# A change to a kernel

A Trainium2 kernel in raw Bass. Each change is traced through the code before it is run; then its result is given, and at the end why.

## The inputs

From the reference program:

~~~python
D_MODEL = 1024
BATCH = 1
SEQ = 256
DEPTH = 1
CHUNK = 64
GMLP_BLOCK = 128
GMLP_GROUPS = 4
GMLP_WIDTH = D_MODEL
GMLP_GROUP_DIM = GMLP_WIDTH // GMLP_GROUPS
SB_HEADS = 16
SB_HEAD_DIM = 64
SB_WIDTH = SB_HEADS * SB_HEAD_DIM
SB_QBLOCK = 128
D_FF = 2816
N_BRANCHES = 2
D_IN = 2 * GMLP_WIDTH + 3 * SB_WIDTH + N_BRANCHES * D_MODEL
EPS = 1e-6
DEPTH_2 = 2
N_HEADS = 16
HEAD_DIM = D_MODEL // N_HEADS
D_FF_2 = 4 * D_MODEL
N_A_LAYERS = DEPTH_2 // 2
N_B_LAYERS = DEPTH_2 - N_A_LAYERS
MOBA_BLOCK = 256
MOBA_TOPK = 3
MOBA_Q_CHUNK = 16
FOX_Q_BLOCK = 128
RMS_EPS = 1e-6
NEG_INF = -1e30
_drawn_inputs = setup_inputs
def setup_inputs(seed=0):
    out = dict(first_inputs(seed))
    for name, value in second_inputs(seed + 1).items():
        if name != "x":
            out[name + "_2"] = value
    return out
def setup_inputs(seed=0):
    import zlib
    import numpy as np
    out = dict(_drawn_inputs(seed))
    spreads = {}
    factors = {'b_gate': 5.164,
     'gmlp_ln_g': 4.17,
     'gmlp_ln_b': 3.738,
     'ff2_norm': 2.975,
     'attn_norm_2': 8.0,
     'kv_norm_2': 8.0,
     'mlp_norm_2': 3.553,
     'final_norm_2': 2.854}
    for name, (base, spread) in spreads.items():
        noise = np.random.default_rng([zlib.crc32(name.encode()), seed]).standard_normal(out[name].shape)
        drawn = base * np.exp(spread * noise) if base else spread * noise
        out[name] = __import__('jax').numpy.asarray(drawn.astype(out[name].dtype))
    for name, factor in factors.items():
        out[name] = (out[name] * factor).astype(out[name].dtype)
    return out
~~~

## The kernel

This version passes the check below. Parts that the changes do not touch are left out, as marked.

~~~python
from contextlib import ExitStack
import numpy as np
import concourse.bass as bass
from concourse import mybir
from concourse.alu_op_type import AluOpType as ALU
ACT = mybir.ActivationFunctionType
F32 = mybir.dt.float32
F32R = mybir.dt.float32r
BF16 = mybir.dt.bfloat16
I32 = mybir.dt.int32
AX_X = mybir.AxisListType.X
ds = bass.ds
P = 128
D = 1024
KT = D // P
TOK = 2
S = TOK * P
HEADS = 16
DH = 64
PAIRS = HEADS // 2
FF = 2816
FFC = 256
MLPC = 512
N_FF = FF // FFC
# ... lines 25 to 33 left out
WIDE = 1024
AHEAD = 4
# ... lines 36 to 42 stand in the diff
    return {"up_done": 3 * n, "g_done": 4 * n, "nrm_done": 2 * n, "act_done": n, "h_done": n, "ht_hi": n, "ht_lo": n,
            "diag_done": 1, "rbc_ready": 1, "rbc_done": 1, "x_done": 4, "units": RING * n}
def mlp_sems(n):
    return {"up_done": 3 * n, "g_done": 4 * n, "h_done": 2 * n, "ht_hi": 2 * n, "ht_lo": 2 * n, "x_done": 4,
            "units": RING * n}
def att_sems(extra):
    return {"diag_done": 1, "rbc_ready": 1, "rbc_done": 1, "vall_done": 4, "v_done": PAIRS, "qt_done": PAIRS,
            "kt_done": PAIRS, "z_ready": HEADS, "r_ready": HEADS, "w_done": HEADS, "y_ready": PAIRS,
            "y_hi": PAIRS, "y_lo": PAIRS, "units": RING + 2 * PAIRS, **extra}
STICK = {"abs_done": HEADS, "exp_done": HEADS, "ln_done": HEADS, "sp_done": HEADS, "spm_done": HEADS,
# ... lines 53 to 69 stand in the diff
]
def begins():
    now, at = {}, {}
    for name, adds in PHASES:
        at[name] = dict(now)
# ... lines 75 to 80 left out
def at(phase, key):
    return AT[phase].get(key, 0)
# ... lines 83 to 103 left out
def two_blocks(nc, x_in, ff1_norm, ff1_w_gate, ff1_w_up, ff1_w_down, mix_norm, w_in, b_gate, gmlp_ln_g,
# ... lines 105 to 108 left out
    with ctx:
# ... lines 110 to 117 left out
        side = sb("side", [P, TOK, D])
# ... lines 119 to 130 left out
        ident = sb("ident", [P, P])
# ... lines 132 to 135 left out
        gain_rows = sb("gain_rows", [P, P])
# ... lines 137 to 175 left out
        bank = [ctx.enter_context(nc.psum_tensor(f"bank{n}", [P, 512], F32)) for n in range(8)]
        up_bank, t_bank = bank[4:8], bank[6:8]
        q_bank, k_bank, rbc_bank = bank[0], bank[1], bank[4]
        def y_bank(phase, pr):
            return bank[4] if phase == "stick" and pr == PAIRS - 1 else bank[3]
# ... lines 181 to 187 stand in the diff
            "qt_done", "kt_done", "v_done", "z_ready", "r_ready",
# ... lines 189 to 198 left out
        qkv_moba = [tiles(moba_w_qkv_2[0])[:, :, n * D:(n + 1) * D] for n in range(3)]
        kv = tiles(w_kv_2)
# ... lines 201 to 208 stand in the diff
            return (ht_hi, ht_lo) if m % 2 == 0 else (yt_hi, yt_lo)
# ... lines 210 to 215 left out
        def _(sp):
            def room(c, i):
                sp.wait_ge(s["lo_ready"], RING + c - RAW + 1 + RING * i)
            def send(c, i, dst, src):
                sp.dma_start(dst, src).then_inc(landed[c % RAW], 16)
            def slot(c, k, w):
                return raw[:, c % RAW, 0:w].rearrange("p (k n) -> p k n", k=k)
            def small_loads():
                rows = [mix_norm[0:1], ff2_norm[0:1], attn_norm_2[0:1], attn_norm_2[1:2],
                        mlp_norm_2[0:1], mlp_norm_2[1:2], kv_norm_2.rearrange("(a n) -> a n", a=1)]
                for n, g in enumerate(rows):
                    sp.dma_start(gain_rows[8 * n + 8:8 * n + 16, :], g.rearrange("a (k p) -> (a k) p", p=P))\
                        .then_inc(s["rows_in"], 16)
                sp.dma_start(gain_rows[64:68, :], gmlp_b_s[0]).then_inc(s["rows_in"], 16)
# ... lines 230 to 236 stand in the diff
                    c, i = c + RING * i, 0
                    for j in range(4):
                        room(c + j, i)
# ... lines 240 to 245 stand in the diff
                        room(c + j, i)
                        send(c + j, i, slot(c + j, 1, 512),
                             wd[:, ds(2 * chunk + j % 2, 1), (j // 2) * 512:(j // 2) * 512 + 512])
                gate_up(b, 0, 0)
                if after_first:
                    after_first()
                for i in range(0, N_FF - 1):
                    gate_up(b + 4, i, i + 1)
                    down(b + 8, i, i)
                down(b + RING * N_FF - 4, 0, N_FF - 1)
            def mlp_units(phase, w_up, w_down):
                b = at(phase, "units")
                wu, wd = tiles(w_up), tiles(w_down)
                def up(c, i, chunk):
                    c, i = c + RING * i, 0
                    for j in range(4):
                        room(c + j, i)
                        send(c + j, i, slot(c + j, 2, 1024), wu[:, 2 * j:2 * j + 2, ds(chunk * MLPC, MLPC)])
# ... lines 264 to 274 left out
            def side_load(n):
                if 2 <= n < 6:
                    tok, half = divmod(n - 2, 2)
                    sp.dma_start(gates[:, tok, half * D:(half + 1) * D],
                                 b_gate[:, half * D:(half + 1) * D].broadcast_to([P, D])).then_inc(s["gate_in"], 16)
                if n == 6:
                    sp.dma_start(row_gain[:], final_norm.rearrange("(a n) -> a n", a=1).broadcast_to([P, D]))\
                        .then_inc(s["gain_in2"], 16)
            def norm_rows():
                sp.wait_ge(s["sp_done"], HEADS)
                sp.wait_ge(s["r_ready"], HEADS)
                for row, dst in zip((gmlp_ln_g, gmlp_ln_b), ln_rows):
                    sp.dma_start(dst, row.rearrange("a g c -> a (g c)").broadcast_to([P, D])).then_inc(s["blk1_in"], 16)
# ... lines 288 to 305 left out
            def proj_units(phase, w, col):
                b, n = at(phase, "units"), dict(PHASES)[phase]["units"] // RING
                def body(i, first):
                    for e in range(2):
                        for j in range(4):
                            c = b + RING * i + 4 * e + j
                            room(c, 0)
                            if n > 1 and e == 0 and j == 0:
                                sp.sem_inc(s["sp_turns"], 1)
# ... lines 315 to 322 left out
            def out_units(phase, w):
                for n, (e, j) in enumerate(OUT_ORDER):
# ... lines 325 to 332 stand in the diff
            proj_units("branch_b", wbb, lambda i: 0)
            proj_units("branch_a", wba, lambda i: 0)
            proj_units("w_out", wout, lambda i: 0)
            ff_units("ff2", ff2_w_gate, ff2_w_up, ff2_w_down)
# ... lines 337 to 342 left out
            for tok in range(TOK):
                sp.wait_ge(s["second_out"], tok + 1)
                sp.dma_start(out[0, tok * P:(tok + 1) * P, 512:D], side[:, tok, 512:D]).then_inc(s["stored"], 16)
            sp.wait_ge(s["stored"], 32 * TOK)
        @block.gpsimd
        def _(pool):
            count = {"n": 0}
            def const(ins, name="const_done"):
# ... lines 351 to 357 stand in the diff
                                     pattern=[[-1, P]], channel_multiplier=1))
# ... lines 359 to 435 left out
            pool.wait_ge(s["x_done"], at("turn_ff2", "x_done"))
# ... lines 437 to 450 left out
            pool.wait_ge(s["x_done"], at("stat_moba", "x_done"))
# ... lines 452 to 458 left out
            gate_row(1)
# ... lines 460 to 466 stand in the diff
                if c >= UNITS:
# ... lines 468 to 471 left out
                act.activation(w_hi[:, c % RING, 0:w], raw[:, c % RAW, 0:w], ACT.Copy).then_inc(s["hi_ready"], 1)
            def stat(phase, ready=None):
                if ready is None:
                    act.preload_act_table_set("sqrt_and_others")
                for tok in range(TOK):
                    if ready is None:
                        act.wait_ge(s["x_done"], at(phase, "x_done"))
                    elif tok == 0:
                        ready()
                    act.activation(work[2][:].rearrange("p a b -> p (a b)"), x[:, tok, :], ACT.Square,
                                   scale=1.0 / 32.0, accum_out=ms[:, tok:tok + 1]).then_inc(s["ms_done"], 1)
                    act.wait_ge(s["ms_done"], at(phase, "ms_done") + tok + 1)
                    act.activation(rms[:, tok:tok + 1], ms[:, tok:tok + 1], ACT.Sqrt, bias=eps[:])\
                        .then_inc(s["rms_done"], 1)
            def inverse_root(phase, dst=rstd):
                act.wait_ge(s["x_done"], at(phase, "x_done"))
                for tok in range(TOK):
                    act.activation(work[2][:].rearrange("p a b -> p (a b)"), x[:, tok, :], ACT.Square,
                                   scale=1.0 / 32.0, accum_out=ms[:, tok:tok + 1]).then_inc(s["ms_done"], 1)
                    act.wait_ge(s["ms_done"], at(phase, "ms_done") + tok + 1)
                act.activation(rms[:], ms[:], ACT.Ln, bias=eps[:]).then_inc(s["rms_done"], 1)
# ... lines 493 to 506 stand in the diff
                def chunk(c, m, before=lambda: None):
                    hi(c + 4)
                    hi(c + 5)
                    before()
                    hi(c + 6)
                    hi(c + 7)
                    if gated:
                        if m == 0:
                            act.wait_ge(s["rbc_ready"], at(phase, "rbc_ready") + 1)
                            act.activation(rbc[:], bank[7][:, 0:S], ACT.Copy).then_inc(s["rbc_done"], 1)
                        act.wait_ge(s["nrm_done"], at(phase, "nrm_done") + 2 * m + 1)
                        act.activation(work[2][:, 0, :], work[1][:, 0, :], ACT.Silu).then_inc(s["act_done"], 1)
                    if m < n - 1:
                        hi(c + 8)
                        hi(c + 9)
                    if m > 1:
                        consumed(act, c + 3 - RING)
                    for t in range(parts):
                        act.wait_ge(s["h_done"], at(phase, "h_done") + parts * m + t + 1)
                        src = work[2][:, 1, :] if gated else work[1][:, t, :]
                        act.activation(flat(h_buffers(m)[0][:, 2 * t:2 * t + 2, :]), src, ACT.Copy)\
                            .then_inc(s["ht_hi"], 1)
                    for u in range(10 if m < n - 1 else 8, 12):
                        hi(c + u)
                chunk(b, 0, stats)
                for m in range(1, n):
                    chunk(b + RING * m, m)
            def attention(phase, soft, turn_b, stats):
# ... lines 535 to 537 left out
                def values(e):
                    consumed(act, b + 6 * e + 3)
                    for tok in range(TOK):
                        act.activation(side[:, tok, e * 512:(e + 1) * 512], bank[6 * e + tok][:], ACT.Copy,
                                       scale=rstd[:, tok:tok + 1]).then_inc(s["vall_done"], 1)
                def first_part(pr, e):
                    for h in range(2):
                        if soft:
                            act.wait_ge(s["sm_done"], own + 2 * pr + h + 1)
                            for t, cols in ((0, slice(0, P)), (1, slice(P, 3 * P))):
                                ins = act.activation(work[1][:, h, cols], work[0][:, h, cols], ACT.Exp,
                                                     scale=-1.0, bias=mx[:, h, t:t + 1],
# ... lines 550 to 564 left out
                def second_part(pr, e):
                    if pr:
                        act.wait_ge(s["y_ready"], at(phase, "y_ready") + pr)
                    for h in range(2):
                        act.wait_ge(s["r_ready"], hp + 2 * pr + h + 1)
                        src = t_bank[h] if soft else bank[4 + 2 * e + h]
# ... lines 571 to 667 left out
            def gelu(m, e, c, i):
                for tok in range(TOK):
                    consumed(act, c, i)
                    act.activation(a_uv[:, tok, ds(m * 512, 512)], bank[2 * e + tok][:], ACT.Gelu,
                                   scale=rstd[:, tok:tok + 1])\
# ... lines 673 to 686 left out
            act.wait_ge(s["gain_cols"], 1)
            for u in range(AHEAD):
# ... lines 689 to 695 stand in the diff
                      lambda: inverse_root("stat_mix"))
# ... lines 697 to 718 left out
            act.wait_ge(s["gain_prod"], 1)
# ... lines 720 to 730 left out
            act.activation(wf_hi[:], wf[:], ACT.Copy).then_inc(s["wf_hi_done"], 1)
# ... lines 732 to 738 left out
            for tok in range(TOK):
                act.wait_ge(s["x_done"], at("mlp1", "x_done") + tok + 1)
# ... lines 741 to 746 left out
            for tok in range(TOK):
                act.wait_ge(s["x_done"], at("mlp1", "x_done") + 2 + tok + 1)
# ... lines 749 to 758 left out
                act.dma_start(out[0, tok * P:(tok + 1) * P, first], side[:, tok, first]).then_inc(s["stored"], 16)
        @block.vector
        def _(dve):
            def lo(c, i=0):
                c, i = c + RING * i, 0
                if c >= UNITS:
                    return
                w = UNIT[c][0]
                dve.wait_ge(s["hi_ready"], c + 1 + RING * i)
                dve.tensor_tensor(w_lo[:, c % RING, 0:w], raw[:, c % RAW, 0:w],
                                  w_hi[:, c % RING, 0:w].bitcast(F32), ALU.subtract).then_inc(s["lo_ready"], 1)
            def root(phase, dst=rstd):
                for tok in range(TOK):
                    dve.wait_ge(s["rms_done"], at(phase, "rms_done") + tok + 1)
                    dve.reciprocal(dst[:, tok:tok + 1], rms[:, tok:tok + 1]).then_inc(s["rstd_done"], 1)
            def scaled(tok):
                dve.scalar_tensor_tensor(x[:, tok, :], x[:, tok, :], rstd_f[:, tok:tok + 1], row_gain[:],
                                         ALU.mult, ALU.mult).then_inc(s["x_done"], 1)
            def final(phase):
                for tok in range(TOK):
                    dve.wait_ge(s["rms_done"], at(phase, "rms_done") + tok + 1)
                    dve.reciprocal(rstd_f[:, tok:tok + 1], rms[:, tok:tok + 1]).then_inc(s["rstd_done"], 1)
# ... lines 781 to 792 stand in the diff
                            else:
# ... lines 794 to 800 stand in the diff
                    lo(c + 5)
                    before()
# ... lines 803 to 833 left out
                    for t in range(1 if gated else 2):
                        dve.wait_ge(s["ht_hi"], at(phase, "ht_hi") + (m if gated else 2 * m + t) + 1)
                        high, low = (flat(v[:, 2 * t:2 * t + 2, :]) for v in h_buffers(m))
                        dve.tensor_tensor(low, work[2][:, 1, :] if gated else work[1][:, t, :],
                                          high.bitcast(F32), ALU.subtract)\
# ... lines 839 to 845 stand in the diff
            def diagonal(phase):
                dve.wait_ge(s["rstd_done"], at(phase, "rstd_done"))
                for tok in range(TOK):
                    ins = dve.tensor_scalar(diag[:, tok, :], ident[:], rstd[:, tok:tok + 1], None, ALU.mult)
# ... lines 850 to 854 left out
            def add_half(phase, scale, half, last_unit):
                consumed(dve, last_unit)
                first = 2 * half if phase in ("ff1", "ff2", "mlp0", "mlp1") else 4 * half
                for tok in range(TOK):
                    v = x[:, tok, half * 512:(half + 1) * 512]
                    by = rstd_sq[:, tok:tok + 1] if scale is None else scale
                    dve.scalar_tensor_tensor(v, bank[first + tok][:], by, v, ALU.mult, ALU.add)\
                        .then_inc(s["x_done"], 1)
# ... lines 863 to 869 left out
            def attention(phase, kind, turn_b, stats):
# ... lines 871 to 877 left out
                def k_evac(c, e, src=k_bank):
                    consumed(dve, c + 1)
                    dve.tensor_tensor(kt[:, e, :], src[:, 0:S], rbc[:], ALU.mult).then_inc(s["kt_done"], 1)
# ... lines 881 to 962 left out
                if kind != "fox":
                    lo(b + 11)
# ... lines 965 to 973 stand in the diff
                first_part(PAIRS - 1)
                if kind == "stick":
# ... lines 976 to 1007 left out
            def gated(phase, half):
                def evac(m, e, c, i):
                    for tok in range(TOK):
# ... lines 1011 to 1015 left out
                        else:
# ... lines 1017 to 1019 left out
                            dve.tensor_tensor(v, v, t, ALU.add).then_inc(s["m_done"], 1)
                return evac
            def w_o(phase, between):
                b = at(phase, "units")
                for u in (5, 6):
                    lo(b + u)
                add_half(phase, 1.0, 0, b + 4)
# ... lines 1027 to 1036 stand in the diff
            dve.wait_ge(s["gain_cols"], 1)
            for u in range(AHEAD):
                turned("turn_ff1", u // 2, [(xt_lo, xt_hi, 0)], (u % 2,))
                lo(u)
            def first_stats():
                root("stat_ff1")
                diagonal("ff1")
            def small_copies():
                dve.wait_ge(s["gain_ready"], 2)
                dve.tensor_copy(gain[:, 8:76], bank[4][:, 8:76]).then_inc(s["gain_cols"], 1)
                dve.wait_ge(s["ws_ready"], 1)
                w3 = bank[5][:].rearrange("p (g t) -> p g t", g=GROUPS)
                dve.memset(wst[CHUNK:P, :, 0:CHUNK], 0.0)
                dve.tensor_copy(wst[0:CHUNK, :, :], w3[0:CHUNK, :, :])
# ... lines 1051 to 1057 stand in the diff
            chunks("a_in")
            for n in range(TOK * GROUPS):
# ... lines 1060 to 1068 left out
            dve.wait_ge(s["blk1_in"], 32)
# ... lines 1070 to 1116 left out
            turned("turn_m", 1, [(yt_lo, yt_hi, None)])
            for u in (5, 6, 7):
                lo(b + u)
            add_half("w_out", 1.0, 0, b + 3)
# ... lines 1121 to 1129 stand in the diff
                diagonal("ff2")
            ffn("ff2", N_FF, ff2_stats)
            ffn_end("ff2", 0.5, lambda: turned("turn_moba", 0, [(xt_lo, xt_hi, 10)]))
            def two_roots():
                dve.wait_ge(s["gain_in2"], 16)
# ... lines 1135 to 1161 left out
            for tok in range(TOK):
# ... lines 1163 to 1167 left out
                dve.scalar_tensor_tensor(v, bank[2 + tok][:], rstd_sq[:, tok:tok + 1], v, ALU.mult, ALU.add)\
                    .then_inc(s["x_done"], 1)
                dve.wait_ge(s["x_done"], at("mlp1", "x_done") + 2 + tok + 1)
# ... lines 1171 to 1179 left out
        def _(pe):
# ... lines 1181 to 1189 left out
                return [buf[:, k, cols] for buf in pairs]
# ... lines 1191 to 1209 stand in the diff
                        hooks[j]()
# ... lines 1211 to 1214 left out
                    for k in (2 * j, 2 * j + 1):
                        for tok in range(TOK):
                            ins = three(banks[tok][:], part(src, k, tok_cols(tok)), [v[:, k % 2, :] for v in w],
# ... lines 1218 to 1224 stand in the diff
                for tok in range(TOK):
                    ins = pe.matmul(dst[:, tok * P:(tok + 1) * P], ones[:], diag[:, tok, :], start=True, stop=True)
                ins.then_inc(s["rbc_ready"], 1)
            def ffn(phase, turn_phase, n, start, end, third=lambda: None, opening=lambda: None):
                b, gated = at(phase, "units"), phase in ("ff1", "ff2")
                tiles_in = 2 if gated else 4
                parts = 1 if gated else 2
                def up(c, m, first_wait=None, hooks={}):
                    for j in range(4):
                        if j in hooks:
                            hooks[j]()
                        if m == 0 and j < 3:
                            pe.wait_ge(s["hi_ready"], c + j + 1)
                        else:
                            ready(c + j)
                        if first_wait:
                            first_wait(j)
                        w_h, w_l = slot(c + j, 2, 1024)
                        def high(q):
                            if j == 0 and m == 1 and q == 3 and gated:
                                pe.wait_ge(s["rbc_done"], at(phase, "rbc_done") + 1)
                            if j == 0 and m > 1:
                                pe.wait_ge(s["g_done"], at(phase, "g_done") + 4 * (m - 1) + q + 1)
                            for k in (2 * j, 2 * j + 1):
                                ins = pe.matmul(up_banks(m)[q][:], w_h[:, k % 2, q * P:(q + 1) * P],
                                                flat(xt[:, k, :, :]), start=k == 0, stop=False,
                                                skip_group_check=True)
                            return ins
                        def low(q):
                            for k in (2 * j, 2 * j + 1):
                                ins = pe.matmul(up_banks(m)[q][:, 0:S], w_l[:, k % 2, q * P:(q + 1) * P],
                                                xt_hi[:, k, :], start=False, stop=k == KT - 1,
                                                skip_group_check=True)
                            return ins
                        if j < 3:
                            for q in range(4):
                                ins = high(q)
                            if m == 0:
                                ready(c + j)
                            for q in range(4):
                                ins = low(q)
                        else:
                            for q in range(4):
                                ins = high(q) if q % 2 == 0 else low(q)
                                ins = low(q) if q % 2 == 0 else high(q)
                                if q < 3:
                                    ins.then_inc(s["up_done"], 1)
                        ins.then_inc(s["used"], 1)
                def last_down(c, m):
# ... lines 1274 to 1282 left out
                    for j in range(2):
                        ready(c + j)
                        if j == 0:
                            pe.wait_ge(s["ht_lo"], at(phase, "ht_lo") + parts * (m + 1))
# ... lines 1287 to 1293 left out
                def down(c, m, last):
                    for j in range(4):
# ... lines 1296 to 1298 left out
                        if j == 0:
                            pe.wait_ge(s["ht_lo"], at(phase, "ht_lo") + parts * (m + 1))
                        half, n_k = j // 2, tiles_in // 2
                        w = slot(c + j, n_k, n_k * 512)
                        for k in range(n_k):
                            row = (j % 2) * n_k + k
                            for tok in range(TOK):
                                ins = three(bank[2 * half + tok][:], part(h_buffers(m), row, tok_cols(tok)),
# ... lines 1307 to 1313 stand in the diff
                    if m == 0:
                        opening()
                    up(b + RING * m + 4, m + 1)
# ... lines 1317 to 1323 left out
            def attention(phase, kind, turn_phase, turn_b, fill):
                b = at(phase, "units")
                hp = at(phase, "z_ready")
                sets = 2 if kind == "fox" else 1
# ... lines 1328 to 1331 left out
                def project(c, n, half, banks=(q_bank, k_bank)):
                    if half == 0:
                        ready(c + n)
                    dst, src = banks[n], (xq, xkv)[n]
# ... lines 1336 to 1365 left out
                def middle(pr, e):
                    if kind != "stick" and pr:
                        pe.wait_ge(s["w_done"], hp + 2 * pr)
                    for h in range(2):
                        if kind == "stick":
                            pe.wait_ge(s["spm_done"], at(phase, "spm_done") + 2 * pr + h + 1)
                            z, sp = z_bank(e, h), work[1]
# ... lines 1373 to 1411 left out
                rows_times(b, 0, bank[0:2], xkv, first_wait=stationary(turn_phase, sets), hooks={1: turn_b})
# ... lines 1413 to 1438 left out
                def first_scores():
                    if kind == "fox":
                        pe.wait_ge(s["cn_done"], 1)
                    scores(0, 0)
# ... lines 1443 to 1448 stand in the diff
                    gate_sums()
# ... lines 1450 to 1480 left out
            def chunk(phase, c, i, m, e, src, first_wait=None, hooks={}, bank_wait=False):
# ... lines 1482 to 1484 left out
                rows_times(c, i, bank[first:first + 2], src, first_wait=first_wait, hooks=hooks)
# ... lines 1486 to 1500 left out
            def rest_of_outputs(phase, next_turn):
                for n in (4, 5, 6):
                    out_unit(phase, n)
                turn_x(next_turn, 0, phase)
                out_unit(phase, 7)
            XT, YT = (xt_hi, xt_lo), (yt_hi, yt_lo)
# ... lines 1507 to 1523 stand in the diff
                pe.transpose(bank[4][:, 0:76], gain_rows[0:76, :], ident[0:76, 0:76]).then_inc(s["gain_ready"], 1)
                pe.wait_ge(s["ws_in"], 16)
                for g in range(GROUPS):
                    ins = pe.transpose(bank[5][:, g * P:(g + 1) * P], ws[:, g, :], ident[:])
                ins.then_inc(s["ws_ready"], 1)
# ... lines 1529 to 1535 stand in the diff
            b = at("a_in", "units")
            chunk("a_in", b + 4, 0, 1, 1, XT)
            for i in range(1, 2):
                for e in range(2):
                    chunk("a_in", b + 4 * e, i, 2 * i + e, e, XT, bank_wait=True)
            b = at("gates", "units")
            for i in range(0, 2):
                for e in range(2):
                    chunk("gates", b + 4 * e, i, 2 * i + e, e, XT, bank_wait=True)
            pe.wait_ge(s["y_lo"], PAIRS)
            for n in range(TOK * GROUPS):
                tok, g = divmod(n, GROUPS)
                pe.wait_ge(s["v_ln"], GROUPS * (tok + 1))
                ins = pe.matmul(bank[4 + 2 * tok + g // 2][:, (g % 2) * GD:(g % 2 + 1) * GD], wst[:, g, :],
                                a_uv[:, tok, g * GD:(g + 1) * GD], start=True, stop=True)
# ... lines 1551 to 1557 stand in the diff
            chunk("branch_b", b, 0, 0, 0, YT)
            turn("turn_a", u_half, 0, 1, ya_written)
            chunk("branch_b", b + 4, 0, 1, 1, YT, hooks={1: lambda: turn("turn_a", u_half, 1, 1, ya_written)})
            b = at("branch_a", "units")
            pe.wait_ge(s["pj_done"], at("branch_a", "pj_done") - 2)
# ... lines 1563 to 1569 stand in the diff
            chunk("w_out", b + 4, 0, 1, 1, YT, hooks={3: lambda: turn_x("turn_ff2", 0, "w_out")})
            ffn("ff2", "turn_ff2", N_FF, lambda: turn_x("turn_ff2", 1, "w_out"),
                lambda: turn_x("turn_moba", 0, "ff2"))
# ... lines 1573 to 1597 left out
~~~

## The check

Each version is built for the chip and then run in the instruction-level simulator with its race detector on. The run must end, and the outputs must be finite and agree with the reference within bounds. A version can fail by a data race, a semaphore race, a deadlock, NaN or inf, wrong values, a read of memory that it has not written, or a refusal by the build. The simulator fills memory that was never written with NaN and refuses most reads of bytes that still belong to an earlier tile. The race detector takes semaphore waits and drains, with what follows from them, as order. Queue order serves between TensorE's matmuls and transposes, except in the row-tile case below; on another engine it does not order a compute instruction's write after an earlier compute instruction's read, whatever the distance. It also counts as data races, when nothing orders them, two engines on one PSUM bank and 32-partition quadrant, reads included; two matmuls from different row tiles of one tiling mode into one bank and quadrant; and two Pool instructions in which different Q7 cores both read or both write the same 16 partitions, the cores being counted from each operand's start partition. A wait on an engine's compute instruction covers its earlier compute instructions. Most reads of SBUF or PSUM bytes last written under another tensor's name are refused, padding included.

## Change 1, to the kernel above

~~~diff
--- before.py
+++ after.py
@@ -36,7 +36,7 @@
 WARM = 10
 OUT_ORDER = ((0, 0), (0, 1), (0, 2), (1, 0), (0, 3), (1, 1), (1, 2), (1, 3))
 PROJ_SEMS = lambda chunks: {"pj_done": 2 * chunks}
-TR = lambda sets: {"tr_ready": 4, "tr_hi": 8 * sets, "tr_lo": 8 * sets}
+TR = lambda sets, ends=4: {"tr_ready": ends, "tr_hi": 8 * sets, "tr_lo": 8 * sets}
 STAT = {"ms_done": 2, "rms_done": 2, "rstd_done": 2}
 ROOT = {"ms_done": 2, "rms_done": 1, "rstd_done": 1}
 def ff_sems(n):
@@ -53,17 +53,17 @@
          "wm_done": HEADS}
 SOFT = {"bias_done": HEADS, "sm_done": HEADS, "p_done": HEADS, "rs_done": HEADS, "pn_done": HEADS}
 PHASES = [
-    ("turn_ff1", TR(1)), ("stat_ff1", STAT), ("ff1", ff_sems(N_FF)),
-    ("turn_mix", TR(1)), ("stat_mix", ROOT), ("stick", att_sems(STICK)),
+    ("turn_ff1", TR(1, 8)), ("stat_ff1", STAT), ("ff1", ff_sems(N_FF)),
+    ("turn_mix", TR(1, 8)), ("stat_mix", ROOT), ("stick", att_sems(STICK)),
     ("a_in", {**PROJ_SEMS(4), "units": 16}), ("gates", {**PROJ_SEMS(4), "units": 16}),
     ("branch_b", {**PROJ_SEMS(2), "units": 8}), ("turn_a", TR(1)), ("branch_a", {**PROJ_SEMS(2), "units": 8}),
     ("turn_m", TR(1)), ("w_out", {"units": 8, "x_done": 4}),
     ("turn_ff2", TR(1)), ("stat_ff2", STAT), ("ff2", ff_sems(N_FF)),
-    ("turn_moba", TR(1)), ("stat_final1", {**ROOT, "x_done": 2}),
+    ("turn_moba", TR(1, 8)), ("stat_final1", {**ROOT, "x_done": 2}),
     ("stat_moba", ROOT), ("moba", att_sems(SOFT)),
     ("w_o0", {"units": 8, "x_done": 4}),
     ("turn_mlp0", TR(1)), ("stat_mlp0", STAT), ("mlp0", mlp_sems(N_MLP)),
-    ("turn_fox", TR(2)), ("stat_fox", ROOT), ("fox", att_sems(SOFT)),
+    ("turn_fox", TR(2, 8)), ("stat_fox", ROOT), ("fox", att_sems(SOFT)),
     ("w_o1", {"units": 8, "x_done": 4}),
     ("turn_mlp1", TR(1)), ("stat_mlp1", STAT), ("mlp1", mlp_sems(N_MLP)),
     ("final2", STAT),
@@ -181,7 +181,7 @@
         landed = [sem(f"landed{n}") for n in range(RAW)]
         s = {name: sem(name) for name in (
             "hi_ready", "lo_ready", "used",
-            "x_in", "rows_in", "gain_in", "gain_ready", "gain_cols", "gain_prod", "gain_in2", "blk1_in", "ws_ready", "wst_done",
+            "x_in", "x_in2", "rows_in", "gain_in", "gain_ready", "gain_cols", "gain_prod", "gain_in2", "blk1_in", "ws_ready", "wst_done",
             "ws_in", "pool_turns", "sp_turns", "const_done", "const2_done", "gate_in", "wf_in", "row2_in", "zero_done",
             "ms_done", "rms_done", "rstd_done", "rprod_done", "half_done", "diag_done", "rbc_ready", "rbc_done", "vall_done", "tr_ready", "tr_hi", "tr_lo",
             "up_done", "g_done", "nrm_done", "act_done", "h_done", "ht_hi", "ht_lo", "x_done", "rsq_done",
@@ -201,8 +201,18 @@
         qkv_fox = [tiles(fox_w_q_2[0]), kv[:, :, 0:D], kv[:, :, D:2 * D]]
         qkv_stick = [win[:, :, (2 + n) * D:(3 + n) * D] for n in range(3)]
         wo = [tiles(w_o_2[n]) for n in range(2)]
-        def turn_banks(phase, half):
-            return bank[4 + 2 * half:6 + 2 * half] if phase == "turn_ff1" else t_bank
+        def four_banks(phase):
+            return phase in ("turn_ff1", "turn_mix", "turn_moba", "turn_fox")
+        def turn_place(phase, k):
+            if four_banks(phase):
+                return bank[4 + k % 4][:, 0:S]
+            return t_bank[k % 4 // 2][:, (k % 2) * S:(k % 2 + 1) * S]
+        def turn_groups(phase, half):
+            ks = list(range(4 * half, 4 * half + 4))
+            return [[k] for k in ks] if four_banks(phase) else [ks[0:2], ks[2:4]]
+        def turn_ends(phase, half):
+            n = 4 if four_banks(phase) else 2
+            return at(phase, "tr_ready") + n * half
         def up_banks(m):
             return bank[0:4] if m == 0 else up_bank
         def h_buffers(m):
@@ -230,7 +240,7 @@
                 sp.dma_start(gain_rows[68:76, :], final_norm.rearrange("(k p) -> k p", p=P))\
                     .then_inc(s["rows_in"], 16)
                 sp.dma_start(ws, gmlp_w_s[0].rearrange("g t s -> t g s")).then_inc(s["ws_in"], 16)
-            def ff_units(phase, w_gate, w_up, w_down, after_first=None):
+            def ff_units(phase, w_gate, w_up, w_down, after_first=None, after_unit=None):
                 b = at(phase, "units")
                 wg, wu, wd = tiles(w_gate[0]), tiles(w_up[0]), tiles(w_down[0])
                 def gate_up(c, i, chunk):
@@ -240,6 +250,8 @@
                         for half, w in enumerate((wg, wu)):
                             send(c + j, i, slot(c + j, 2, 1024)[:, :, half * FFC:(half + 1) * FFC],
                                  w[:, 2 * j:2 * j + 2, ds(chunk * FFC, FFC)])
+                        if after_unit and chunk == 0 and j == 0:
+                            after_unit()
                 def down(c, i, chunk):
                     c, i = c + RING * i, 0
                     for j in range(4):
@@ -325,8 +337,11 @@
                     c = at(phase, "units") + n
                     room(c, 0)
                     send(c, 0, slot(c, 2, 1024), w[:, 2 * j:2 * j + 2, e * 512:(e + 1) * 512])
-            sp.dma_start(x[:, 0, :], x_in[0, 0:P, :]).then_inc(s["x_in"], 16)
-            ff_units("ff1", ff1_w_gate, ff1_w_up, ff1_w_down, small_loads)
+            sp.dma_start(x[:, 0, 0:512], x_in[0, 0:P, 0:512]).then_inc(s["x_in"], 16)
+            def second_columns():
+                for tok in range(TOK):
+                    sp.dma_start(x[:, tok, 512:D], x_in[0, tok * P:(tok + 1) * P, 512:D]).then_inc(s["x_in2"], 16)
+            ff_units("ff1", ff1_w_gate, ff1_w_up, ff1_w_down, small_loads, second_columns)
             att_units("stick", *qkv_stick)
             proj_units("a_in", win, lambda i: D - D * i)
             proj_units("gates", win, lambda i: 5 * D + D * i)
@@ -351,7 +366,6 @@
                 ins.then_inc(s[name], 1)
                 count["n"] += 1
                 pool.wait_ge(s[name], count["n"])
-            pool.dma_start(gain_rows[0:8, :], ff1_norm.rearrange("a (k p) -> (a k) p", p=P)).then_inc(s["gain_in"], 16)
             pool.memset(eps[:], EPS).then_inc(s["zero_done"], 1)
             const(pool.memset(ident[:], 0.0))
             const(pool.affine_select(out=ident[:], in_=ident[:], compare_op=ALU.not_equal, fill=1.0, base=0,
@@ -460,7 +474,8 @@
             pairs("fox")
         @block.scalar
         def _(act):
-            act.dma_start(x[:, 1, :], x_in[0, P:2 * P, :]).then_inc(s["x_in"], 16)
+            act.dma_start(gain_rows[0:8, :], ff1_norm.rearrange("a (k p) -> (a k) p", p=P)).then_inc(s["gain_in"], 16)
+            act.dma_start(x[:, 1, 0:512], x_in[0, P:2 * P, 0:512]).then_inc(s["x_in"], 16)
             act.preload_act_table_set("sqrt_and_others")
             def hi(c, i=0):
                 c, i = c + RING * i, 0
@@ -493,14 +508,19 @@
                 act.wait_ge(s["rms_done"], at(phase, "rms_done") + 1)
                 act.activation(dst[:], rms[:], ACT.Exp, scale=-0.5).then_inc(s["rstd_done"], 1)
             def turned(phase, half, sets, parts=(0, 1)):
-                banks = turn_banks(phase, half)
-                for b in parts:
-                    act.wait_ge(s["tr_ready"], at(phase, "tr_ready") + 2 * half + b + 1)
-                    for k in range(4 * half + 2 * b, 4 * half + 2 * b + 2):
-                        for dst, g in sets:
-                            src = banks[b][:, (k % 2) * S:(k % 2 + 1) * S]
+                low = at(phase, "tr_lo") + 4 * len(sets) * half
+                for m, (dst, g) in enumerate(sets):
+                    for n, ks in enumerate(turn_groups(phase, half)):
+                        if ks[0] % 4 // 2 not in parts:
+                            continue
+                        if m == 0:
+                            act.wait_ge(s["tr_ready"], turn_ends(phase, half) + n + 1)
+                        else:
+                            act.wait_ge(s["tr_lo"], low + 4 * (m - 1) + ks[-1] % 4 + 1)
+                        for k in ks:
                             scale = 1.0 if g is None else gain[:, 8 * g + k:8 * g + k + 1]
-                            act.activation(dst[:, k, :], src, ACT.Copy, scale=scale).then_inc(s["tr_hi"], 1)
+                            act.activation(dst[:, k, :], turn_place(phase, k), ACT.Copy, scale=scale)\
+                                .then_inc(s["tr_hi"], 1)
             def ffn(phase, n, stats):
                 b, gated = at(phase, "units"), phase in ("ff1", "ff2")
                 parts = 1 if gated else 2
@@ -689,7 +709,10 @@
                 turned("turn_ff1", u // 2, [(xt_hi, 0)], (u % 2,))
                 hi(u)
             act.wait_ge(s["zero_done"], 1)
-            ffn("ff1", N_FF, lambda: stat("stat_ff1", lambda: act.wait_ge(s["x_in"], 32)))
+            def x_here():
+                act.wait_ge(s["x_in"], 32)
+                act.wait_ge(s["x_in2"], 32)
+            ffn("ff1", N_FF, lambda: stat("stat_ff1", x_here))
             act.wait_ge(s["gain_cols"], 2)
             turned("turn_mix", 0, [(xt_hi, 1)])
             attention("stick", False, lambda: turned("turn_mix", 1, [(xt_hi, 1)]),
@@ -781,12 +804,14 @@
                     dve.wait_ge(s["rstd_done"], at(phase, "rstd_done") + tok + 1)
                     scaled(tok)
             def turned(phase, half, sets, parts=(0, 1)):
-                banks = turn_banks(phase, half)
-                for b in parts:
-                    dve.wait_ge(s["tr_hi"], at(phase, "tr_hi") + len(sets) * (4 * half + 2 * b + 2))
-                    for k in range(4 * half + 2 * b, 4 * half + 2 * b + 2):
-                        for low, high, g in sets:
-                            src = banks[b][:, (k % 2) * S:(k % 2 + 1) * S]
+                done = at(phase, "tr_hi") + 4 * len(sets) * half
+                for m, (low, high, g) in enumerate(sets):
+                    for n, ks in enumerate(turn_groups(phase, half)):
+                        if ks[0] % 4 // 2 not in parts:
+                            continue
+                        dve.wait_ge(s["tr_hi"], done + 4 * m + ks[-1] % 4 + 1)
+                        for k in ks:
+                            src = turn_place(phase, k)
                             if g is None:
                                 dve.tensor_tensor(low[:, k, :], src, high[:, k, :].bitcast(F32), ALU.subtract)\
                                     .then_inc(s["tr_lo"], 1)
@@ -794,7 +819,7 @@
                                 dve.scalar_tensor_tensor(low[:, k, :], src, gain[:, 8 * g + k:8 * g + k + 1],
                                                          high[:, k, :].bitcast(F32), ALU.mult, ALU.subtract)\
                                     .then_inc(s["tr_lo"], 1)
-            def ffn(phase, n, stats, ahead=lambda: None):
+            def ffn(phase, n, stats):
                 b, gated = at(phase, "units"), phase in ("ff1", "ff2")
                 def chunk(c, m, before=lambda: None):
                     lo(c + 4)
@@ -839,7 +864,6 @@
                             .then_inc(s["ht_lo"], 1)
                     for u in (10, 11) if m < n - 1 else (8, 9):
                         lo(c + u)
-                ahead()
                 chunk(b, 0, stats)
                 for m in range(1, n):
                     chunk(b + RING * m, m)
@@ -965,9 +989,9 @@
                 if kind != "fox":
                     lo(b + 12)
                 q_evac(b + 10, 1)
-                k_evac(b + 10, 1)
                 if kind == "fox":
                     lo(b + 12)
+                k_evac(b + 10, 1)
                 lo(b + 13)
                 for pr in range(PAIRS - 2):
                     cycle(b + 12 + 2 * pr, pr, pr % 2)
@@ -1027,10 +1051,10 @@
                 for u in (7, 8):
                     lo(b + u)
                 between()
-                for u in (9, 10):
+                lo(b + 9)
+                add_half(phase, 1.0, 1, b + 7)
+                for u in (10, 11):
                     lo(b + u)
-                add_half(phase, 1.0, 1, b + 7)
-                lo(b + 11)
             dve.sem_inc(s["lo_ready"], RING)
             dve.wait_ge(s["gain_ready"], 1)
             dve.tensor_copy(gain[:, 0:8], bank[2][:, 0:8]).then_inc(s["gain_cols"], 1)
@@ -1051,7 +1075,10 @@
                 dve.tensor_copy(wst[CHUNK:P, :, CHUNK:P], w3[CHUNK:P, :, CHUNK:P]).then_inc(s["wst_done"], 1)
                 dve.wait_ge(s["gain_cols"], 2)
                 dve.tensor_tensor(gain[:, 80:88], gain[:, 68:76], gain[:, 24:32], ALU.mult).then_inc(s["gain_prod"], 1)
-            ffn("ff1", N_FF, first_stats, small_copies)
+            def first_sides():
+                small_copies()
+                first_stats()
+            ffn("ff1", N_FF, first_sides)
             ffn_end("ff1", 0.5, lambda: turned("turn_mix", 0, [(xt_lo, xt_hi, 1)]))
             attention("stick", "stick", lambda: turned("turn_mix", 1, [(xt_lo, xt_hi, 1)]),
                       lambda: None)
@@ -1121,9 +1148,9 @@
             for u in (8, 9):
                 lo(b + u)
             turned("turn_ff2", 0, [(xt_lo, xt_hi, 2)])
-            for u in (10, 11):
-                lo(b + u)
+            lo(b + 10)
             add_half("w_out", 1.0, 1, b + 7)
+            lo(b + 11)
             turned("turn_ff2", 1, [(xt_lo, xt_hi, 2)])
             def ff2_stats():
                 root("stat_ff2")
@@ -1191,19 +1218,19 @@
             def tok_cols(tok):
                 return slice(tok * P, (tok + 1) * P)
             def turn(phase, src, half, sets=1, wait=None):
-                if half and phase != "turn_ff1":
+                if half:
                     pe.wait_ge(s["tr_lo"], at(phase, "tr_lo") + 4 * sets)
-                wait(half)
-                banks = turn_banks(phase, half)
-                for b in range(2):
-                    for k in range(4 * half + 2 * b, 4 * half + 2 * b + 2):
-                        for tok in range(TOK):
-                            o = (k % 2) * S + tok * P
-                            ins = pe.transpose(banks[b][:, o:o + P], src[:, tok, k * P:(k + 1) * P], ident[:])
-                    ins.then_inc(s["tr_ready"], 1)
+                for tok in range(TOK):
+                    wait(half, tok)
+                    for ks in turn_groups(phase, half):
+                        for k in ks:
+                            ins = pe.transpose(turn_place(phase, k)[:, tok * P:(tok + 1) * P],
+                                               src[:, tok, k * P:(k + 1) * P], ident[:])
+                        if tok == TOK - 1:
+                            ins.then_inc(s["tr_ready"], 1)
             def turn_x(phase, half, before, sets=1):
                 turn(phase, x, half, sets,
-                     lambda half: pe.wait_ge(s["x_done"], at(before, "x_done") + 2 * half + 2))
+                     lambda half, tok: pe.wait_ge(s["x_done"], at(before, "x_done") + 2 * half + tok + 1))
             def rows_times(c, i, banks, src, js=range(4), first_wait=None, hooks={}):
                 for j in js:
                     if j in hooks:
@@ -1218,7 +1245,7 @@
                                         k == 0, k == KT - 1)
                     ins.then_inc(s["used"], 1)
             def stationary(phase, sets=1):
-                return lambda j: pe.wait_ge(s["tr_lo"], at(phase, "tr_lo") + sets * (2 * j + 2))
+                return lambda j: pe.wait_ge(s["tr_lo"], at(phase, "tr_lo") + 4 * sets * (j // 2) + 2 * (j % 2) + 2)
             def token_rows(phase):
                 pe.wait_ge(s["diag_done"], at(phase, "diag_done") + 1)
                 dst = bank[7] if phase in ("ff1", "ff2") else rbc_bank
@@ -1307,7 +1334,7 @@
                                             [v[:, k, :] for v in w], m == 0 and row == 0,
                                             last and row == tiles_in - 1)
                         ins.then_inc(s["used"], 1)
-                up(b, 0, stationary(turn_phase), {1: start, 2: third})
+                up(b, 0, stationary(turn_phase), {1: start, 3: third})
                 if gated:
                     token_rows(phase)
                 for m in range(n - 1):
@@ -1443,6 +1470,7 @@
                 if kind == "fox":
                     token_rows(phase)
                     gate_rows()
+                    pe.wait_ge(s["tr_lo"], at(turn_phase, "tr_lo") + 16)
                     first_pair(0)
                     gate_turns()
                     first_pair(1)
@@ -1507,17 +1535,17 @@
             pe.sem_inc(s["used"], RING)
             pe.wait_ge(s["zero_done"], 1)
             pe.wait_ge(s["const_done"], 2)
-            for n in range(WARM):
+            for n in range(WARM // 2):
                 pe.transpose(bank[3][:, 0:P], ident[:], ident[:])
             pe.wait_ge(s["gain_in"], 16)
             pe.transpose(bank[2][:, 0:8], gain_rows[0:8, :], ident[0:8, 0:8]).then_inc(s["gain_ready"], 1)
             for n in range(WARM // 2):
                 pe.transpose(bank[3][:, 0:P], ident[:], ident[:])
-            def x_loaded(half):
-                pe.wait_ge(s["x_in"], 32)
+            def x_loaded(half, tok):
+                pe.wait_ge(s["x_in2" if half else "x_in"], 32)
             turn("turn_ff1", x, 0, 1, x_loaded)
-            turn("turn_ff1", x, 1, 1, x_loaded)
             def small_turns():
+                pe.wait_ge(s["tr_lo"], at("turn_ff1", "tr_lo") + 8)
                 pe.wait_ge(s["const_done"], 6)
                 pe.wait_ge(s["gain_cols"], 1)
                 pe.wait_ge(s["rows_in"], 16 * 9)
@@ -1529,7 +1557,7 @@
             def small_taken():
                 pe.wait_ge(s["gain_cols"], 2)
                 pe.wait_ge(s["wst_done"], 1)
-            ffn("ff1", "turn_ff1", N_FF, lambda: None, lambda: turn_x("turn_mix", 0, "ff1"),
+            ffn("ff1", "turn_ff1", N_FF, lambda: turn("turn_ff1", x, 1, 1, x_loaded), lambda: turn_x("turn_mix", 0, "ff1"),
                 small_turns, small_taken)
             attention("stick", "stick", "turn_mix", lambda: turn_x("turn_mix", 1, "ff1"), gelu_in)
             pe.wait_ge(s["y_lo"], PAIRS - 1)
@@ -1551,7 +1579,7 @@
                 if g % 2:
                     ins.then_inc(s["smix_ready"], 1)
             u_half = a_uv[:, :, D:2 * D]
-            def ya_written(half):
+            def ya_written(half, tok):
                 pe.wait_ge(s["ya_done"], TOK * GROUPS)
             pe.wait_ge(s["pj_done"], at("branch_b", "pj_done"))
             b = at("branch_b", "units")
@@ -1563,7 +1591,7 @@
             chunk("branch_a", b, 0, 0, 0, XT, stationary("turn_a"))
             pe.wait_ge(s["pj_done"], at("branch_a", "pj_done"))
             def turn_m(half):
-                turn("turn_m", side, half, 1, lambda half: pe.wait_ge(s["m_done"], 2 * half + 2))
+                turn("turn_m", side, half, 1, lambda half, tok: pe.wait_ge(s["m_done"], 2 * half + tok + 1))
             chunk("branch_a", b + 4, 0, 1, 1, XT, hooks={3: lambda: turn_m(0)})
             b = at("w_out", "units")
             chunk("w_out", b, 0, 0, 0, YT, stationary("turn_m"), {1: lambda: turn_m(1)})
~~~

### Trace

Step 1, the hunks in order.
- `TR` gets `ends`; turn_ff1, turn_mix, turn_moba and turn_fox add 8 to `tr_ready`, the rest 4.
- New semaphore `x_in2`. `turn_banks` becomes `turn_place`, `turn_groups`, `turn_ends`: four-bank phases put tile k in bank 4+k%4, columns 0:256; others keep banks 6, 7.
- SP loads x columns 0:512 of token tile 0, then 512:1024 of both tiles after the first ff1 unit.
- The `gain_rows[0:8]` load moves from Pool to ACT; ACT loads x tile 1 columns 0:512.
- ACT and DVE `turned` become set-major. `x_here` waits on both loads.
- DVE `small_copies` moves into `before`; `k_evac(b + 10, 1)` follows `lo(b + 12)` in fox; `add_half` moves up in `w_o` and w_out.
- PE `turn` loops tok outermost; `stationary` is recounted; `third` moves to hook 3; fox gets a wait on `tr_lo` +16; fewer warm transposes; turn_ff1 half 1 becomes hook 1; `small_turns` waits on `tr_lo` 8; the wait lambdas take tok.

Step 2, `tr_ready` counts. Four-bank: groups [0],[1],[2],[3] end at base+1..4, and half 1 at base+5..8, giving 8. Two-bank: groups [0,1],[2,3] end at 1, 2 and at 3, 4, giving 4. PE increments only at `tok == TOK - 1`, once per group, and `enumerate` counts skipped groups too. ACT waits on `turn_ends + n + 1`. The numbers match `TR`.

Step 3, could ACT read a bank that PE still writes? With four banks, tok 1 of tile 0 ends bank 4's writes and increments; PE goes on to bank 5. With two banks, tok 0 fills k=0..3, then tok 1 of k=0,1 ends bank 6 before the increment. Each transpose has its own columns and accumulates nothing, so clearing a bank's written bits costs nothing. The increment rides the matmul itself, which the Trainium skill's PSUM page names as a real completion signal. Closed.

Step 4, ACT against DVE on one bank, a conflict even for two reads. Set 0: DVE waits for `tr_hi` at done+k%4+1, after ACT's read. Set 1 in fox: ACT waits for `low + 4*(m-1) + k%4 + 1`, i.e. DVE's set 0 read of that bank; DVE then waits for done+4+k%4+1. Half 1 in fox starts from base+8, matching 4·2. No pair touches one bank unordered.

Step 5, reuse by half 1. `pe.wait_ge(s["tr_lo"], at + 4 * sets)` now holds for turn_ff1 too: 4 for one set, 8 for two. The last `tr_lo` of half 0 follows every read of banks 4..7.

Step 6, the start of ff1. PE half 0 waits for `x_in` 32; two DMAs of 16 give exactly 32. ACT and DVE run u=0,1: tiles 0..3, units 0,1. PE `up` j=0 waits for `hi_ready` and for `tr_lo` 0+0+2=2, then runs. Hook 1 waits for `tr_lo` 4, reached at DVE u=1, and for `x_in2` 32. ACT u=2 waits for `tr_ready` 5, which hook 1 raises. j=1 needs 4, j=2 needs 6, j=3 needs 8: the turn produces 6 at u=2 and 8 at u=3. Does SP reach `second_columns`? It follows unit 0, whose `room` is covered by `dve.sem_inc(s["lo_ready"], RING)`. No cycle.

Step 7, bank 2 holds the gain transpose and is then written by `up` m=0. DVE's copy precedes its first `tr_lo`, which PE waits for. The gain row DMA on ACT raises `gain_in` 16, and PE waits on it. The unwritten columns of x are not read early: half 0 reads k=0..3 only, `stat` calls `x_here`.

Step 8, does the moved `small_copies` deadlock? DVE does units 0..3, then lo(4), lo(5), then waits for `gain_ready` 2. PE raises it in hook 3, which needs units 0..2, `tr_lo` 8, `rows_in` 144 (seven rows, `gmlp_b_s`, `final_norm` = 9 DMAs) and `ws_in`. None needs later DVE work. ACT hi(4), hi(5) come before its `stat`, and SP issues `small_loads` before unit 4. PE's `token_rows` then waits for `diag_done`, which DVE gives after the copies. Banks 4 and 5 are free since `tr_lo` 8 ends the turn's reads; `small_taken` still guards `up` m=1. Closed.

Step 9, new use of banks 4 and 5 by turn_mix, turn_moba and turn_fox. Half 0 waits for `x_done` at+1; DVE's `add_half` waits for a down product of the last chunk, which needs `ht_lo` and hence every read of the up banks. `x_done` rises tok by tok, so 2·half+tok+1 names the slice read. Half 1 then completes at `tr_lo` 8 by j=3 for one set, before `token_rows` takes bank 4, if that follows the values product; those lines are left out.

Step 10, fox. `stationary` waits 2, 4, 10, 12: set 0 only. Is `xkv` set 0? The call and the definition of `xkv` are left out. The set-1 reads of banks 4..7 may outlive count 12. `first_pair(0)` is behind the wait for +16. `token_rows` before it writes bank 4; it waits for `diag_done`, and if DVE runs `turn_b` before `stats`, that covers all 16 increments; the order is not printed. What `gate_rows` reads is not printed either, but it follows `token_rows` in PE order.

Step 11, `k_evac` after lo(b+12) in fox. lo waits for `hi_ready` b+13, which requires unit b+4 used, an earlier projection. ACT's position for that hi is left out. No printed line makes it need `kt_done` of pair 1.

Step 12, `w_o` and w_out. `add_half` waits for unit b+7, needing lo up to b+7, which precedes it. The later lo(b+10), lo(b+11) serve the next phase only. Bank reads 4, 5 of half 1 are away from turn banks 6, 7. turn_m: m_done 2·half+tok+1 follows the tok loop of `evac`, and its banks were released by `tr_lo` of turn_a. `third` at hook 3 alters only ff1, the only printed call that passes it.

Step 13, weighing. No printed line yields a fault. The riskiest access is fox's use of set 1 and of banks 4..7 after the weakened `stationary`; `pe.wait_ge(s["tr_lo"], at(turn_phase, "tr_lo") + 16)` closes it for the pairs, while `token_rows` rests on `diag_done`. If the forecast fails, a data race there comes first. A pass is expected.

Verdict before the run: it passes the check (chance of passing: 77 in 100).

### Result

The version passed the check. It also gave the right result on a Trainium2 chip.

## Why change 1 passed

A near version failed with a data race:

~~~text
PsumBankConflict: PSUM bank conflict (core 0): DVE READ(bank4) and the earlier Activation READ(bank4) both use PSUM bank 4, partitions 0-31, and nothing orders them: the earlier instruction is Activation instruction #4 and engine DVE is only synchronized with Activation instructions through #3.
Prior Instruction I-1509 : ACT Activation out=[dt.float32r@xt_set+512:[[4096, 128], [1, 256]]] in=[dt.float32@bank4_set+256:[[512, 128], [1, 256]], 0, dt.float32@gain_set+1:[[88, 128], [1, 1]], 0] func=ActivationFunctionType.Copy  update:S[tr_hi]++1
[cut]
~~~

From that version to this one (the hunks that bear on the fault; 7 others are left out):

~~~diff
--- before.py
+++ after.py
@@ -202,6 +202,16 @@
         qkv_stick = [win[:, :, (2 + n) * D:(3 + n) * D] for n in range(3)]
         wo = [tiles(w_o_2[n]) for n in range(2)]
-        def turn_banks(phase, half):
-            return bank[4 + 2 * half:6 + 2 * half] if phase == "turn_ff1" else t_bank
+        def four_banks(phase):
+            return phase in ("turn_ff1", "turn_mix", "turn_moba", "turn_fox")
+        def turn_place(phase, k):
+            if four_banks(phase):
+                return bank[4 + k % 4][:, 0:S]
+            return t_bank[k % 4 // 2][:, (k % 2) * S:(k % 2 + 1) * S]
+        def turn_groups(phase, half):
+            ks = list(range(4 * half, 4 * half + 4))
+            return [[k] for k in ks] if four_banks(phase) else [ks[0:2], ks[2:4]]
+        def turn_ends(phase, half):
+            n = 4 if four_banks(phase) else 2
+            return at(phase, "tr_ready") + n * half
         def up_banks(m):
             return bank[0:4] if m == 0 else up_bank
@@ -499,13 +509,17 @@
                 act.activation(dst[:], rms[:], ACT.Exp, scale=-0.5).then_inc(s["rstd_done"], 1)
             def turned(phase, half, sets, parts=(0, 1)):
-                banks = turn_banks(phase, half)
+                low = at(phase, "tr_lo") + 4 * len(sets) * half
                 for m, (dst, g) in enumerate(sets):
-                    for b in parts:
+                    for n, ks in enumerate(turn_groups(phase, half)):
+                        if ks[0] % 4 // 2 not in parts:
+                            continue
                         if m == 0:
-                            act.wait_ge(s["tr_ready"], at(phase, "tr_ready") + 2 * half + b + 1)
-                        for k in range(4 * half + 2 * b, 4 * half + 2 * b + 2):
-                            src = banks[b][:, (k % 2) * S:(k % 2 + 1) * S]
+                            act.wait_ge(s["tr_ready"], turn_ends(phase, half) + n + 1)
+                        else:
+                            act.wait_ge(s["tr_lo"], low + 4 * (m - 1) + ks[-1] % 4 + 1)
+                        for k in ks:
                             scale = 1.0 if g is None else gain[:, 8 * g + k:8 * g + k + 1]
-                            act.activation(dst[:, k, :], src, ACT.Copy, scale=scale).then_inc(s["tr_hi"], 1)
+                            act.activation(dst[:, k, :], turn_place(phase, k), ACT.Copy, scale=scale)\
+                                .then_inc(s["tr_hi"], 1)
             def ffn(phase, n, stats):
                 b, gated = at(phase, "units"), phase in ("ff1", "ff2")
@@ -791,11 +805,12 @@
                     scaled(tok)
             def turned(phase, half, sets, parts=(0, 1)):
-                banks = turn_banks(phase, half)
                 done = at(phase, "tr_hi") + 4 * len(sets) * half
                 for m, (low, high, g) in enumerate(sets):
-                    for b in parts:
-                        for k in range(4 * half + 2 * b, 4 * half + 2 * b + 2):
-                            dve.wait_ge(s["tr_hi"], done + 4 * m + k % 4 + 1)
-                            src = banks[b][:, (k % 2) * S:(k % 2 + 1) * S]
+                    for n, ks in enumerate(turn_groups(phase, half)):
+                        if ks[0] % 4 // 2 not in parts:
+                            continue
+                        dve.wait_ge(s["tr_hi"], done + 4 * m + ks[-1] % 4 + 1)
+                        for k in ks:
+                            src = turn_place(phase, k)
                             if g is None:
                                 dve.tensor_tensor(low[:, k, :], src, high[:, k, :].bitcast(F32), ALU.subtract)\
@@ -1202,13 +1219,12 @@
                 return slice(tok * P, (tok + 1) * P)
             def turn(phase, src, half, sets=1, wait=None):
-                if half and phase != "turn_ff1":
+                if half:
                     pe.wait_ge(s["tr_lo"], at(phase, "tr_lo") + 4 * sets)
-                banks = turn_banks(phase, half)
                 for tok in range(TOK):
                     wait(half, tok)
-                    for b in range(2):
-                        for k in range(4 * half + 2 * b, 4 * half + 2 * b + 2):
-                            o = (k % 2) * S + tok * P
-                            ins = pe.transpose(banks[b][:, o:o + P], src[:, tok, k * P:(k + 1) * P], ident[:])
+                    for ks in turn_groups(phase, half):
+                        for k in ks:
+                            ins = pe.transpose(turn_place(phase, k)[:, tok * P:(tok + 1) * P],
+                                               src[:, tok, k * P:(k + 1) * P], ident[:])
                         if tok == TOK - 1:
                             ins.then_inc(s["tr_ready"], 1)
~~~

The easiest place to break was the shared reading of a turned bank by ACT and DVE. The rule comes from the message and from the Trainium skill's PSUM page: two engines on one bank and 32-partition quadrant collide, reads included and columns apart.

The near version kept two tiles in a bank, `(k % 2) * S`, yet DVE waited per tile, `done + 4 * m + k % 4 + 1`. With tile 0 counted, DVE could read bank 4 while ACT was still reading tile 1 there, and nothing ordered the two reads. The named ACT instruction reads `bank4_set+256` with `gain_set+1`, which is k=1, and DVE was synchronized only through #3.

Now `bank[4 + k % 4][:, 0:S]` gives each tile of a half its own bank in the four-bank phases. The two-bank phases wait on `ks[-1] % 4 + 1`: 2 for tiles 0 and 1, 4 for tiles 2 and 3, which is after ACT's last read of that bank.

For fox's second set ACT waits on `low + 4 * (m - 1) + ks[-1] % 4 + 1`, so it reads a bank again only after DVE's first-set read. The near version had no such wait; whether that alone would fail was not run.

The trace in hindsight. The forecast was right. Step 4 decided it: it treats two reads as a conflict and follows `tr_hi` and `tr_lo` through both sets. It works only the one-tile-per-bank case; in the two-bank phases `ks[-1]` gives 2 and 4, which closes them as well.

The recounts hold: `tr_ready` adds 8 or 4, fox's `stationary` waits are 2, 4, 10 and 12, and `rows_in` reaches 16 · 9 = 144.

Steps 9, 10 and 11 rest partly on left-out lines: the order of `token_rows` after the values product, the definition of `xkv`, DVE's order of `turn_b` before `stats`, what `gate_rows` reads, and ACT's place for `hi`. The pass settles those doubts for the checker, and the correct chip run agrees.

To carry over. When two engines both read PSUM tiles and a wait is made finer, from per bank to per tile, check that each bank holds one tile or that the wait still covers the other engine's last read in that bank. Check each further pass over the same banks in the opposite direction too.
